# Two transformer layers: forgetting and dilated attention, each followed by an MLP

A Trainium2 kernel in Tile, and a series of changes to it. Each change is traced through the code, then its result is given.

The kernel streams weights as `raw` tiles, splits each into `wh` and `wl` with five slots per tag, and accumulates three matmuls per k step into PSUM banks tagged "acc0", "acc1", "tp" and "sc". The generators in `Jobs` trace the work that follows a product (norms, transposes through DRAM, heads, up projections) between the product's steps, and `pin` holds every engine to the order of the trace at each step. In each MLP the pairs of up chunks listed in `WIDE` are computed by seven block products, woven into the ordinary products at the counts that `wide_slots` yields, with row sums prepared by `token_sums`. Tile supplies the semaphores and gives tiles of one tag their slots in the order of their first writes.

## The inputs

The reference program's inputs, by name, type and shape:

~~~text
x: float32 [1, 256, 2048]
fox_w_in: float32 [1, 2048, 6160]
fox_b_f: float32 [1, 16]
fox_q_gain: float32 [1, 128]
fox_k_gain: float32 [1, 128]
fox_w_out: float32 [1, 2048, 2048]
dil_w_in: float32 [1, 2048, 8192]
dil_q_gain: float32 [1, 3, 128]
dil_k_gain: float32 [1, 3, 128]
dil_w_out: float32 [1, 2048, 2048]
mix_norm_g: float32 [2, 2048]
mlp_norm_g: float32 [2, 2048]
mlp_w_up: float32 [2, 2048, 8192]
mlp_w_down: float32 [2, 8192, 2048]
~~~

## The kernel

This version passes the check below. Parts that the changes do not touch are left out, as marked.

~~~python
import math
from contextlib import ExitStack
import concourse.bass as bass
import concourse.tile as tile
from concourse import mybir
from concourse.masks import make_identity
from concourse._compat import with_exitstack
F32 = mybir.dt.float32
F32R = mybir.dt.float32r
I32 = mybir.dt.int32
AF = mybir.ActivationFunctionType
ALU = mybir.AluOpType
AX = mybir.AxisListType
PSUM = bass.MemoryType.PSUM
P = 128
D = 2048
S = 256
NT = S // P
NC = 512
NX = D // NC
KC = D // P
DFF = 4 * D
FH = 16
DH = 8
EPS = 1e-6
BIG = 1e30
SCALE = 128.0 ** -0.5
DILATION = (1, 4, 16)
SPAN = 128
N_SLOPES = 3 * DH
RAW_BUFS = 5
W_BUFS = 5
W_SUB = 2
RAW_SUB = 2
PARTS = ((0, 12), (12, 16))
OUT_PARTS = ((0, 12), (12, 14), (14, 16))
S_BUFS = 5
LAST_DOWN_PARTS = ((0, 8), (8, 12), (12, 16))
HC = NC // 2
PRODUCTS = (((0, 1, 5), (1, 0, 0)), ((2, 0, 1), (3, 1, 3)), ((4, 0, 2), (5, 1, 6)))
SUM_TAGS = ("kh3", "kl3", "kh4", "kl4", "kh5", "kl5", "q0", "q1", "q2", "qkw0", "qkw1", "qkw2", "pT", "t1")
WIDE = ((1, 0), (2, 0), (2, 2), (3, 0), (3, 2))
WIDE_FROM = 15
UP_ALONE = ((2, 3), (2, 3), (), ())
def wide_slots():
    count = WIDE_FROM
    for b, n in WIDE:
        for pr in range(KC // 2):
            while count % 8 not in (7, 2, 5):
                count += 1
            yield count, (b, n, 0, pr)
            yield count, (b, n, 1, pr)
            yield count + 1, (b, n, 2, pr)
            count += 2
        count += count % 8 != 7
        for pr in range(0, KC // 2, 2):
            yield count, (b, n, 3, pr)
            count += count % 8 != 7 or pr % 4 == 2
        count += 1
class Jobs:
    def __init__(self):
        self.now = 0
        self.live = []
        self.done = set()
        self.running = False
        self.each_step = None
    def spawn(self, gen):
        self.live.append([self.now, None, gen])
        if not self.running:
            self._run()
    def _run(self):
        self.running = True
        for job in list(self.live):
            while job[0] <= self.now and (job[1] is None or job[1] in self.done):
                try:
                    got = next(job[2])
# ... lines 77 to 79 left out
                if isinstance(got, int):
                    job[0], job[1] = self.now + got, None
                    if not got:
                        continue
                else:
                    job[1] = got
        self.running = False
    def tick(self):
        self.now += 1
        self._run()
        self.each_step()
    def reach(self, key):
        self.done.add(key)
        self._run()
    def need(self, key):
        tries = 0
        while key not in self.done:
            self.tick()
            tries += 1
            assert tries < 10000, key
@with_exitstack
def trunk(ctx: ExitStack, tc, x, fox_w_in, fox_b_f, fox_q_gain, fox_k_gain, fox_w_out, dil_w_in,
          dil_q_gain, dil_k_gain, dil_w_out, mix_norm_g, mlp_norm_g, mlp_w_up, mlp_w_down, out):
    nc = tc.nc
    jobs = Jobs()
    pinned = {}
    shift = [0]
    def clear(steps):
        return steps + (jobs.now + steps + 1 + shift[0]) % 2
    def pin():
        traced = nc.cur_bb.bb.instructions
        at = len(traced)
        while at and traced[at - 1] is not pinned["last"]:
            at -= 1
        for i in traced[at:]:
            before = pinned.get(i.engine)
            if before is not None:
                tc.add_manual_dep(
                    i, before.name,
                    mybir.DependencyInfo(mybir.DependencyClass.NoSync, mybir.DependencyReason.DATA),
                    reason="in the order of the trace")
            pinned[i.engine] = i
        pinned["last"] = traced[-1]
    const = ctx.enter_context(tc.tile_pool(name="const", bufs=1))
    act = ctx.enter_context(tc.tile_pool(name="act", bufs=1))
    wpool = ctx.enter_context(tc.tile_pool(name="wpool", bufs=1))
    work = ctx.enter_context(tc.tile_pool(name="work", bufs=1))
    small = ctx.enter_context(tc.tile_pool(name="small", bufs=8))
    dram = ctx.enter_context(tc.tile_pool(name="dram", bufs=1, space=bass.MemoryType.DRAM))
    ps_acc = ctx.enter_context(tc.tile_pool(name="ps_acc", bufs=2, space=PSUM))
    ps_tp = ctx.enter_context(tc.tile_pool(name="ps_tp", bufs=2, space=PSUM))
    ps_sc = ctx.enter_context(tc.tile_pool(name="ps_sc", bufs=2, space=PSUM))
    warm = small.tile([P, 1], F32, tag="warm", name="warm", bufs=1)
    pinned["last"] = nc.gpsimd.memset(warm, 0.0).ins
    jobs.each_step = pin
    ident = const.tile([P, P], F32, name="ident")
    make_identity(nc, ident)
    mhalf = const.tile([P, 8], F32, name="mhalf")
    nc.gpsimd.memset(mhalf, -0.5)
    spare = ps_acc.tile([P, NC], F32, tag="acc0", name="spare")
    zeros = work.tile([P, NC], F32R, tag="w", name="zeros", bufs=6)
    nc.vector.memset(zeros.bitcast(F32), 0.0)
    def wake(times):
        for _ in range(times):
            nc.tensor.matmul(spare, zeros[:, 0:P], zeros, start=True, stop=True)
    wake(7)
    gain = const.tile([P, 4 * KC + 8], F32, name="gain")
    MLP_G, FOX_G, DIL_G = 2 * KC + 8, 2 * KC, 2 * KC + 2
    def gain_rows(name, sources):
        rows = work.tile([2 * KC + 8, P], F32, tag="s", name=name, bufs=S_BUFS)
        at = 0
        for src in sources:
            nc.sync.dma_start(rows[at:at + src.shape[0], :], src)
            at += src.shape[0]
        return rows[0:at, :]
    def gain_columns(name, rows, at):
        n = rows.shape[0]
        ps = ps_tp.tile([P, 512], F32, tag="tp", name=f"ps_{name}")
        nc.tensor.transpose(ps[:, :n], rows, ident[:n, :n])
        nc.vector.tensor_copy(gain[:, at:at + n], ps[:, :n])
    per_chunk = "l (c p) -> (l c) p"
    xt = [act.tile([P, NT, NC], F32, tag=f"x{n}", name=f"x{n}") for n in range(NX)]
    xv = x[0].rearrange("(t p) d -> p t d", p=P)
    bf = const.tile([P, FH], F32, name="bf")
    wfs = work.tile([P, KC, 2 * FH], F32R, tag="t1", name="wfs")
    tables = {}
    def distances():
        di = work.tile([P, 3 * P], I32, tag="s", name="di", bufs=S_BUFS)
        nc.gpsimd.iota(di[:, 0:P], pattern=[[-1, P]], base=0, channel_multiplier=1)
        nc.gpsimd.iota(di[:, P:3 * P], pattern=[[-1, 2 * P]], base=P, channel_multiplier=1)
        return di
    def more_constants():
        yield 5
        wf = work.tile([P, KC, FH], F32, tag="t2", name="wf")
# ... lines 174 to 187 left out
        mask = work.tile([P, 3 * P], F32, tag="t0", name="mask")
# ... lines 189 to 193 left out
    def dilation_tables():
# ... lines 195 to 197 left out
        df = work.tile([P, 3 * P], F32, tag="s", name="df", bufs=S_BUFS)
        nc.vector.tensor_copy(df, di)
        for g, r in enumerate(DILATION):
            t = work.tile([P, 3 * P], F32, tag=f"t{g}", name=f"dist{g}")
            ok = work.tile([P, 3 * P], F32, tag="s", name=f"ok{g}", bufs=S_BUFS)
# ... lines 203 to 206 left out
            if r > 1:
                ri = work.tile([P, 3 * P], I32, tag="s", name=f"ri{g}", bufs=S_BUFS)
# ... lines 209 to 222 left out
    def pair_of(w, r, cols):
        at, pieces = 0, []
        for c, width in cols:
            pieces.append(((slice(0, RAW_SUB), slice(at, at + width)),
                           w[r:r + RAW_SUB * P, c:c + width].rearrange("(c p) n -> p c n", p=P)))
            at += width
        return pieces
    def add(w, rows, cols):
        for r in range(rows[0], rows[1], RAW_SUB * P):
            units.append((len(plan), "rows"))
            plan.append(pair_of(w, r, cols))
            for slot in woven["due"].get(woven["count"], ()):
                add_slot(*slot)
            woven["count"] += 1
    def add_slot(w, c, what, pr):
# ... lines 238 to 250 left out
        units.append((woven["at"] + 1, ("crossed", "differences", "sums")[what]))
    def add_group(*chunks, parts=PARTS):
        for a, b in parts:
            for w, cols in chunks:
                add(w, (a * P, b * P), cols)
    def add_out(w):
        add_group(*((w, [(n * NC, NC)]) for n in range(3)), parts=OUT_PARTS)
        for n in range(3, NX):
            add(w, (0, D), [(n * NC, NC)])
# ... lines 260 to 288 left out
    issued = {}
    def move(dst, src):
        nc.sync.dma_start(dst, src)
    def hold(whole):
        if "paced" in issued:
            nc.gpsimd.memset(whole, 0.0)
    state = {"raw": 0, "split": 0, "done": 0}
    raws, splits = [], []
    def load():
        i = state["raw"]
        if i >= len(plan):
            return
        t = wpool.tile([P, RAW_SUB, NC], F32, tag="raw", name=f"raw{i}", bufs=RAW_BUFS)
        for (k, columns), src in plan[i]:
            hold(t)
            for rows in [slice(x, x + 1) for x in range(RAW_SUB)] if i == 1 else [None]:
                nc.sync.dma_start(t[:, k if rows is None else rows, columns], src if rows is None else src[:, rows])
        raws.append(t)
        state["raw"] += 1
    def split(parts=(slice(0, W_SUB),)):
        i = state["split"]
        if i >= len(units):
            return
        hi = wpool.tile([P, W_SUB, NC], F32R, tag="wh", name=f"wh{i}", bufs=W_BUFS)
        lo = wpool.tile([P, W_SUB, NC], F32R, tag="wl", name=f"wl{i}", bufs=W_BUFS)
        splits.append((hi, lo))
        state["split"] += 1
        for part in parts:
            split_part(i, part)
        if parts:
            next_load()
    def split_part(i, part):
        n, of = units[i]
        raw, (hi, lo) = raws[n], splits[i]
        if of == "crossed":
            quarters[:] = [work.tile([P, RAW_SUB, NC], F32, tag=x, name=f"{x}_{n}", bufs=1) for x in ("sd", "v")]
# ... lines 325 to 333 left out
    def next_load():
        n, of = units[state["split"] - 1]
        spent.update({"rows": (n,), "crossed": (n - 1, n)}.get(of, ()))
        while state["done"] in spent:
            state["done"] += 1
        while state["raw"] < min(len(plan), state["done"] + RAW_BUFS):
            load()
    def in_turn(w, apart=NC // 2):
        return w.rearrange("p (b h n) -> p b n h", n=apart, h=2)
    def by_column(acc, apart=NC // 2):
        return acc.rearrange("p (b n h) -> p b h n", n=apart, h=2)
    def halves(t, apart=NC // 2):
        return t.rearrange("p (b h n) -> p b h n", n=apart, h=2)
    used = [0]
    turn = {"next": 0, "only": None}
    def sums(pool=ps_acc, tag=None):
        if tag is None:
            tag = f"acc{turn['next'] if turn['only'] is None else turn['only']}"
            turn["next"] = 1 - turn["next"]
        return [pool.tile([P, NC], F32, tag=tag, name=f"acc{used[0]}_{t}") for t in range(NT)]
# ... lines 354 to 376 left out
    def product(keys, lhs, post):
        acc = sums()
        at_once = turn["only"] is not None
        product_steps(acc, keys, lhs, range(KC), post if at_once else None)
        if not at_once:
            jobs.spawn(post(acc))
    def in_group(new, steps, posts, parts=PARTS):
        banks = []
        for a, b in parts:
            for n, post in enumerate(posts):
                if a == 0:
                    banks.append(new(n))
                steps(banks[n], range(a, b))
                if b == KC:
                    jobs.spawn(post(banks[n]))
    def last_product(keys, lhs, ready):
        parts = [(0, slice(0, NC)), (1, slice(0, S)), (1, slice(S, NC))]
        acc = sums() + [ps_tp.tile([P, NC], F32, tag="tp", name="last")]
        begin = used[0]
        steps = [(k, x) for k in range(KC // 2) for x in range(len(parts))]
        steps += [(k, x) for x in range(len(parts)) for k in range(KC // 2, KC)]
        for k, x in steps:
            jobs.need(keys(k))
            t, cols = parts[x]
            hi, lo = (in_turn(w[:, k % W_SUB, :])[:, 0, cols.start // 2:cols.stop // 2, :]
                      for w in splits[begin + k // W_SUB])
            ah, al = lhs(k)
            tok = slice(t * P, (t + 1) * P)
            first, last = k == 0, k == KC - 1
            to = acc[x][:, 0:cols.stop - cols.start]
            nc.tensor.matmul(to, ah[:, tok], hi, start=first, stop=False)
            nc.tensor.matmul(to, ah[:, tok], lo, start=False, stop=False)
            nc.tensor.matmul(to, al[:, tok], hi, start=False, stop=last)
            if last:
                ready(to, t, cols)
            if k < KC // 2 and x == len(parts) - 1:
                if k % W_SUB == W_SUB - 1:
                    split()
                jobs.tick()
    hT = {}
    rstd = {}
    def norm_begin(tag):
        rstd[tag] = small.tile([P, NT], F32, tag="rstd", name=f"rstd_{tag}", bufs=2)
        hT[tag] = [None] * (KC // 2)
        return small.tile([P, NT, NX], F32, tag="ssp", name=f"ssp_{tag}", bufs=2)
    def transposed_by_dma(tag, col, n):
        tiles = []
        for t in range(NT):
            if tag != "n2" and n == 2:
                if t == 0:
                    both = work.tile([P, 3, 3 * P], F32, tag="sd", name=f"turned_{tag}_{n}", bufs=1)
                tile_ = both.rearrange("p a b -> p (a b)")[:, t * NC:(t + 1) * NC]
            else:
                tile_ = work.tile([P, NC], F32, tag="w", name=f"turned_{tag}_{n}_{t}", bufs=6)
            blocks = dram.tile([4, 32, 4, P], F32, tag="blocks", name=f"blocks_{tag}_{n}_{t}", bufs=4)
            nc.vector.transpose(tile_.rearrange("p (j b r) -> p b j r", j=4, b=4),
                                xt[n][:, t, :].rearrange("p (b j c) -> p b j c", j=4, c=32))
            for i in range(4):
                move(blocks[:, :, i, :].rearrange("j c x -> c j x"),
                     tile_[32 * i:32 * i + 32].rearrange("p (j x) -> p j x", j=4))
            tiles.append((tile_, blocks))
        yield 3
        for tile_, blocks in tiles:
            move(tile_, blocks.rearrange("j c i x -> (j c) (i x)"))
        yield 11 if n else 9
        for half in range(2):
            pr = n * 2 + half
            both = act.tile([P, 2, 2, S], F32R, tag="hT", name=f"hT_{tag}_{pr}", bufs=KC // 2)
            for i in range(2):
                gc = gain[:, col + pr * 2 + i:col + pr * 2 + i + 1]
                for t in range(NT):
                    src = tiles[t][0].rearrange("p (i b r) -> p b i r", i=4, b=4)[:, half * 2 + i]
                    hi, lo = (both[:, i, x, t * P:(t + 1) * P].rearrange("p (i r) -> p i r", i=4) for x in range(2))
                    nc.scalar.activation(hi, src, AF.Copy, scale=gc)
                    nc.vector.scalar_tensor_tensor(lo, src, gc, hi.bitcast(F32), ALU.mult, ALU.subtract)
            hT[tag][pr] = both
            jobs.done.add((tag, pr))
            yield 1
    def token_sums(tag):
        to = work.tile([P, 4, P], F32, tag="vw", name=f"room_{tag}", bufs=1)
        for pr in range(KC // 2):
            yield (tag, pr)
            yield clear(4)
            whole = hT[tag][pr]
            nc.vector.tensor_add(to.rearrange("p (i t) n -> p i (t n)", i=2), whole[:, :, 0, :].bitcast(F32),
                                 whole[:, :, 1, :].bitcast(F32))
            a12, a22, a11, a21 = (to[:, i, :] for i in range(4))
            nc.vector.tensor_add(a21, a21, a22)
            nc.vector.tensor_sub(a11, a11, a21)
            nc.vector.tensor_add(to[:, 0:2, :], to[:, 0:2, :], a11.unsqueeze(1).to_broadcast([P, 2, P]))
            yield 2
            if pr < KC // 2 - 1:
                split_sums = [[work.tile([P, 4, P], F32R, tag=SUM_TAGS[2 * pr + x], name=f"sums_{tag}_{pr}_{x}", bufs=1)
                               for x in range(2)]]
            else:
                three = [work.tile([P, 3, P], F32R, tag="s", name=f"sums_{tag}_{pr}_{x}", bufs=S_BUFS) for x in range(3)]
                split_sums = [three[0:2], (three[2][:, 0:1, :], three[2][:, 1:2, :])]
            sumT[tag, pr] = tuple([x[:, i, :] for x, _ in parts for i in range(x.shape[1])] for parts in
                                  (split_sums, [pieces[::-1] for pieces in split_sums]))
            at = 0
            spans = []
            for hi, lo in split_sums:
                spans.append(to[:, at:at + hi.shape[1], :])
                nc.scalar.copy(hi, spans[-1])
                at += hi.shape[1]
            yield 1
            for (hi, lo), of in zip(split_sums, spans):
                nc.vector.tensor_sub(lo, of, hi.bitcast(F32))
            jobs.done.add(("sums", tag, pr))
    sumT = {}
    def norm_chain(tag, col, n, ssp, wait, later):
        yield wait
        if tag != "n0":
            yield from transposed_by_dma(tag, col, n)
        else:
            for half in range(2):
                pr = n * 2 + half
                both = act.tile([P, 2, 2, S], F32R, tag="hT", name=f"hT_{tag}_{pr}", bufs=KC // 2)
                for i, (pool, of) in enumerate(((ps_tp, "tp"), (ps_sc, "sc"))):
                    pt = pool.tile([P, S], F32, tag=of, name=f"ptx_{tag}_{pr}_{i}")
                    c = (half * 2 + i) * P
                    for t in range(NT):
                        nc.tensor.transpose(pt[:, t * P:(t + 1) * P], xt[n][:, t, c:c + P], ident)
                    gc = gain[:, col + pr * 2 + i:col + pr * 2 + i + 1]
                    nc.scalar.activation(both[:, i, 0, :], pt, AF.Copy, scale=gc)
                    nc.vector.scalar_tensor_tensor(both[:, i, 1, :], pt, gc, both[:, i, 0, :].bitcast(F32),
                                                   ALU.mult, ALU.subtract)
                hT[tag][pr] = both
                jobs.done.add((tag, pr))
                yield 1 if n < 2 else 2
        yield later
        for t in range(NT):
            junk = work.tile([P, NC], F32, tag="t1" if tag in ("n1", "n3") else "vw", name=f"junk_{tag}_{n}_{t}", bufs=1)
            nc.scalar.activation(junk, xt[n][:, t, :], AF.Square, accum_out=ssp[:, t, n:n + 1])
        jobs.done.add((tag, "n", n))
        if n == NX - 1:
            for m in range(NX):
                yield (tag, "n", m)
            ms = small.tile([P, NT], F32, tag="ms", name=f"ms_{tag}", bufs=2)
            rstd[tag, 2] = small.tile([P, NT], F32, tag="rstd2", name=f"rstd2_{tag}", bufs=2)
            nc.vector.tensor_reduce(ms, ssp, AX.X, ALU.add)
            nc.vector.tensor_scalar(ms, ms, 1.0 / D, EPS, ALU.mult, ALU.add)
            nc.gpsimd.tensor_tensor(rstd[tag], ms, mhalf[:, :NT], ALU.pow)
            yield 2 if tag in ("n1", "n3") else 0
            nc.vector.tensor_mul(rstd[tag, 2], rstd[tag], rstd[tag])
            jobs.done.add((tag, "rstd"))
    def lhs_h(tag):
        def get(k):
            both = hT[tag][k // 2]
            return both[:, k % 2, 0, :], both[:, k % 2, 1, :]
        return get
    def keys_h(tag):
        return lambda k: (tag, k // 2)
    def qk_chain(acc, tag, key, parts):
        yield (tag, "rstd")
        sq = []
        for t in range(NT):
            s = work.tile([P, NC], F32, tag="w", name=f"sq_{key}_{t}", bufs=6)
            nc.scalar.activation(halves(s), by_column(acc[t]), AF.Square, scale=rstd[tag][:, t:t + 1])
            sq.append(s)
        ss = small.tile([P, NT, 4], F32, tag="ss", name=f"ss_{key}")
        for t in range(NT):
            nc.vector.tensor_reduce(ss[:, t, :], sq[t].rearrange("p (h d) -> p h d", h=4), AX.X, ALU.add)
        nc.vector.tensor_scalar(ss, ss, 1.0 / P, EPS, ALU.mult, ALU.add)
        rq = small.tile([P, NT, 4], F32, tag="rq", name=f"rq_{key}")
        nc.gpsimd.tensor_tensor(rq, ss, mhalf.rearrange("p (t h) -> p t h", t=NT), ALU.pow)
        yield 4
        qn, turns = [], []
        for t in range(NT):
            nc.vector.tensor_scalar_mul(rq[:, t, :], rq[:, t, :], rstd[tag][:, t:t + 1])
            q = work.tile([P, 4, P], F32, tag="w", name=f"qn_{key}_{t}", bufs=6)
            nc.vector.tensor_mul(q.rearrange("p (h g) d -> p h g d", h=2),
                                 acc[t].rearrange("p (g d h) -> p h g d", h=2, g=2),
                                 rq[:, t, :].rearrange("p (h g) -> p h g", h=2).unsqueeze(3).to_broadcast([P, 2, 2, P]))
            turned = sq[t].rearrange("p (j h r) -> p j h r", j=4, h=4)
            nc.vector.transpose(turned.rearrange("p j h r -> p h j r"), q.rearrange("p h (j c) -> p h j c", c=32))
            blocks = dram.tile([4, 32, 4, P], F32, tag="blocks", name=f"blocks_{key}_{t}", bufs=4)
            for i in range(4):
                move(blocks[:, :, i, :].rearrange("j c x -> c j x"), sq[t][32 * i:32 * i + 32].rearrange("p (j x) -> p j x", j=4))
            qn.append(q)
            turns.append(blocks)
            yield 2
        yield 1
        for t in range(NT):
            yield 2 * t
            move(qn[t], turns[t].rearrange("j c i x -> (j c) (i x)").rearrange("p (h d) -> p h d", h=4))
        yield clear(6)
        for t in range(NT):
            subs = []
            for n, (c, nh, gcol, (whole, hi, lo)) in enumerate(parts):
                keys = hi.shape[2] == S
                src = qn[t].rearrange("p i (h r) -> p h i r", h=4)[:, c // P:c // P + nh]
                to = sq[0].rearrange("p (n i x) -> p n i x", n=2, i=2)[:, n] if t else whole
                nc.scalar.activation(to.rearrange("p h (i r) -> p h i r", i=4), src, AF.Copy, scale=gain[:, gcol:gcol + 1])
                if t == 0 and not keys:
                    continue
                at = slice(t * P, (t + 1) * P) if keys else slice(0, P)
# ... lines 574 to 581 left out
    def v_chain(acc, tag, key, dst):
        yield (tag, "rstd")
        whole, v_hi, v_lo = dst
        by_rstd = [rstd[tag][:, t:t + 1] for t in range(NT)]
        nc.scalar.activation(halves(v_hi), by_column(acc[0]), AF.Copy, scale=by_rstd[0])
        nc.scalar.activation(halves(whole), by_column(acc[1]), AF.Copy, scale=by_rstd[1])
        yield 1
        nc.vector.scalar_tensor_tensor(halves(v_lo), by_column(acc[0]), by_rstd[0], halves(v_hi).bitcast(F32),
                                       ALU.mult, ALU.subtract)
        jobs.done.add(key)
    oT = {}
    def by_token(po):
        return po[:, 0:S].rearrange("p (n b) -> p b n", b=2)
    def pv(pt_sb, vt, cols, o_hi, o_lo, name, apart):
        for i, c in enumerate(cols):
            if i:
                yield 1
            po = ps_sc.tile([P, 512], F32, tag="sc", name=f"po_{name}_{i}")
# ... lines 600 to 609 left out
    def p_turned(p, name, landing):
        turned = work.tile([P, 4, 3, 32], F32, tag="s", name=f"turned_{name}", bufs=S_BUFS)
        nc.vector.transpose(turned.rearrange("p j b r -> p b j r"), p.rearrange("p (b j c) -> p b j c", b=3, c=32))
        blocks = dram.tile([4, 32, 4, 3 * 32], F32, tag="pblocks", name=f"pblocks_{name}", bufs=4)
        for i in range(4):
            move(blocks[:, :, i, :].rearrange("j c x -> c j x"),
                 turned[32 * i:32 * i + 32].rearrange("p j b r -> p j (b r)"))
        yield 5
        move(turned.rearrange("p i b r -> p (i b r)"), blocks.rearrange("j c i x -> (j c) (i x)"))
        yield clear(landing)
        return turned
    def p_split(turned, name):
        both = work.tile([P, 2, S], F32R, tag="pT", name=f"pT_{name}", bufs=1)
        p_hi, p_lo = both[:, 0], both[:, 1]
        first = turned.rearrange("p i b r -> p b i r")[:, 0:2]
        hi, lo = (x.rearrange("p (b i r) -> p b i r", b=2, i=4) for x in (p_hi, p_lo))
        nc.scalar.copy(hi, first)
        yield 2
        nc.vector.tensor_sub(lo, first, hi.bitcast(F32))
        return p_hi, p_lo, turned[:, :, 2, :]
    def heads_pairs(name, slot):
        whole = work.tile([P, 2, 2, P], F32, tag=f"qkw{slot}", name=f"{name}w", bufs=1)
        q = work.tile([P, 2, 2, P], F32R, tag=f"q{slot}", name=f"{name}q", bufs=1)
        k = [work.tile([P, 2, S], F32R, tag=f"k{x}{slot + 3}", name=f"{name}k{x}", bufs=1) for x in "hl"]
        return (whole[:, 0], q[:, 0], q[:, 1]), (whole[:, 1], *k)
    def values(name):
        whole = work.tile([P, NC], F32, tag="vw", name=f"{name}w", bufs=1)
        both = work.tile([P, 2, NC], F32R, tag="v", name=f"{name}hl", bufs=1)
        return whole, both[:, 0], both[:, 1]
    def scores(ps, t, q, k, i):
        (q_whole, q_hi, q_lo), (k_whole, k_hi, k_lo) = q, k
        if t == 0:
            nc.tensor.matmul(ps[:, 0:P], q_whole[:, i, :], k_whole[:, i, :], start=True, stop=True)
            return
        for x, (a, b) in enumerate(((q_hi, k_hi), (q_hi, k_lo), (q_lo, k_hi))):
            nc.tensor.matmul(ps[:, P:3 * P], a[:, i, :], in_turn(b[:, i, :], P // 2), start=x == 0, stop=x == 2)
    c_q = const.tile([P, NT, FH], F32, name="c_q")
    negc = dram.tile([FH, 3 * P], F32, tag="negc", name="negc", bufs=1)
    def gate(tag):
        pf = ps_sc.tile([2 * FH, 2 * S], F32, tag="sc", name="pf")
        for k in range(KC):
            both = hT[tag][k // 2][:, k % 2]
            nc.tensor.matmul(pf, wfs[:, k, :], both.rearrange("p x s -> p (x s)"), start=k == 0, stop=k == KC - 1)
        jobs.spawn(gate_chain(tag, pf))
    def gate_chain(tag, pf):
        yield (tag, "rstd")
        tri = work.tile([P, P], F32, tag="s", name="tri", bufs=S_BUFS)
# ... lines 657 to 659 left out
        ones = work.tile([P, P], F32, tag="s", name="ones", bufs=S_BUFS)
        nc.gpsimd.memset(ones, 1.0)
        f = work.tile([2 * FH, S], F32, tag="s", name="g_f", bufs=S_BUFS)
# ... lines 663 to 665 left out
        pft = ps_sc.tile([P, NT, 2 * FH], F32, tag="sc", name="pft")
        for t in range(NT):
            nc.tensor.transpose(pft[:, t, :], f[:, t * P:(t + 1) * P], ident[:2 * FH, :2 * FH])
        z = small.tile([P, NT, FH], F32, tag="g_z", name="g_z", bufs=1)
# ... lines 670 to 673 left out
        neg = small.tile([P, NT, FH], F32, tag="g_n", name="g_n", bufs=1)
        nc.vector.tensor_scalar(neg, z, -1.0, None, ALU.mult)
        nc.vector.tensor_tensor(neg, neg, z, ALU.min)
        e = small.tile([P, NT, FH], F32, tag="g_e", name="g_e", bufs=1)
        nc.scalar.activation(e, neg, AF.Exp)
        yield 1
        u = small.tile([P, NT, FH], F32, tag="g_u", name="g_u", bufs=1)
# ... lines 681 to 683 left out
        u2 = small.tile([P, NT, FH], F32, tag="g_u2", name="g_u2", bufs=1)
        nc.vector.tensor_mul(u2, u, u)
        s = small.tile([P, NT, FH], F32, tag="g_s", name="g_s", bufs=1)
# ... lines 687 to 691 left out
        lf = small.tile([P, NT, FH], F32, tag="g_lf", name="g_lf", bufs=1)
        nc.vector.scalar_tensor_tensor(lf, s, -2.0, z, ALU.mult, ALU.add)
        yield 10
        pc = ps_sc.tile([P, NT, FH], F32, tag="sc", name="pc")
# ... lines 696 to 700 left out
        pct = ps_sc.tile([FH, S], F32, tag="sc", name="pct")
        for t in range(NT):
            nc.tensor.transpose(pct[:, t * P:(t + 1) * P], c_q[:, t, :], ident)
        ct = work.tile([FH, 3 * P], F32, tag="s", name="g_ct", bufs=S_BUFS)
# ... lines 705 to 708 left out
    def fox_head(j, hh, qT, kT, vt):
# ... lines 710 to 717 left out
        bias = work.tile([P, 3 * P], F32, tag="bias", name=f"bias{h}", bufs=2)
# ... lines 719 to 725 left out
        ps = ps_sc.tile([P, 512], F32, tag="sc", name=f"sc_f{h}")
        for t in range(NT):
            scores(ps, t, qT[hh // 2], kT[hh // 2], hh % 2)
        s = work.tile([P, 3 * P], F32, tag="s", name=f"s_f{h}", bufs=S_BUFS)
        nm = small.tile([P, NT], F32, tag="nm", name=f"nm_f{h}")
        den = small.tile([P, NT], F32, tag="den", name=f"den_f{h}")
# ... lines 732 to 749 left out
        if ("f", j) not in oT:
            oT["f", j] = tuple(
                act.tile([P, 4, S], F32R, tag=f"aT{x}", name=f"oTf{x}_{h}", bufs=KC // 4) for x in "hl")
# ... lines 753 to 755 left out
    def dil_head(q4, i, qTs, kTs, vt):
# ... lines 757 to 760 left out
        s = work.tile([P, 3, 3 * P], F32, tag="sd", name=f"sd{h}", bufs=1)
        for g in range(3):
            yield ("table", g)
            ps = ps_sc.tile([P, 512], F32, tag="sc", name=f"sc_d{h}_{g}")
# ... lines 765 to 770 left out
        nm = small.tile([P, NT], F32, tag="nm", name=f"nm_d{h}")
        den = small.tile([P, NT], F32, tag="den", name=f"den_d{h}")
# ... lines 773 to 781 left out
        p = work.tile([P, 3 * P], F32, tag="s", name=f"p_d{h}", bufs=S_BUFS)
# ... lines 783 to 790 left out
        if ("d", q4) not in oT:
            oT["d", q4] = tuple(
                act.tile([P, 4, S], F32R, tag=f"aT{x}", name=f"oTd{x}_{h}", bufs=KC // 4) for x in "hl")
# ... lines 794 to 800 left out
            def heads_post(g):
                return lambda acc: qk_chain(acc, tag, ("dqk", q4, g),
                                            [(0, 2, DIL_G + g, qTs[g]), (2 * P, 2, DIL_G + 3 + g, kTs[g])])
            def value_post(acc):
                return v_chain(acc, tag, ("dv", q4), vt)
# ... lines 806 to 814 left out
    def add_chain(acc, n, then, ready, scale, late):
        yield scale and (scale, "rstd") or 0
        for t in range(NT):
            at = halves(xt[n][:, t, :])
            if late:
                for h in range(2):
                    of, bufs = ("bias", 2) if t == 0 else (("t0", "t2")[h], 1)
                    y = work.tile([P, HC], F32, tag=of, name=f"y_{scale}_{n}_{t}_{h}_{used[0]}", bufs=bufs)
                    nc.scalar.activation(y, by_column(acc[t])[:, 0, h, :], AF.Copy, scale=rstd[scale, 2][:, t:t + 1])
                    nc.gpsimd.dma_start(xt[n][:, t, h * HC:h * HC + HC], y, accum_op=ALU.add)
                continue
            if scale:
                nc.vector.scalar_tensor_tensor(at, by_column(acc[t]), rstd[scale, 2][:, t:t + 1], at, ALU.mult, ALU.add)
            else:
                nc.vector.tensor_add(at, at, by_column(acc[t]))
            if ready is not None:
                ready(n, t)
        if then is not None:
            jobs.spawn(then(n))
        yield 0
    def final_add(n, tag):
        def ready(acc, t, cols):
            at = halves(xt[n][:, t, :])[:, 0, :, cols.start // 2:cols.stop // 2]
            sums = acc.rearrange("p (n h) -> p h n", h=2)
            nc.vector.scalar_tensor_tensor(at, sums, rstd[tag, 2][:, t:t + 1], at, ALU.mult, ALU.add)
            dst = out[0][t * P:(t + 1) * P, n * NC:(n + 1) * NC].rearrange("p (h n) -> p h n", h=2)
            (nc.scalar if cols.start else nc.sync).dma_start(dst[:, :, cols.start // 2:cols.stop // 2], at)
        return ready
    def out_proj(keys, lhs, then=None, ready=None, scale=None, group=0, parts=OUT_PARTS, late=False):
        posts = [lambda acc, n=n: add_chain(acc, n, then, ready, scale, late) for n in range(NX)]
        if group:
            in_group(lambda n: sums(*(() if n < 2 else (ps_sc, "sc") if scale else (ps_tp, "tp"))),
                     lambda acc, ks: product_steps(acc, keys(0), lhs, ks), posts[0:group], parts)
        for n in range(group, NX):
            if ready is not None and n == NX - 1:
                last_product(keys(n), lhs, final_add(n, scale))
            else:
                product(keys(n), lhs, posts[n])
    def store(n, t):
        nc.sync.dma_start(out[0][t * P:(t + 1) * P, n * NC:(n + 1) * NC], xt[n][:, t, :])
    def up_chain(acc, key, n, aT):
        yield 0
        rows = [work.tile([P, NC], F32, tag="w", name=f"a_{key}_{n}_{t}", bufs=6) for t in range(NT)]
        for t in range(NT):
            nc.scalar.activation(halves(rows[t]), by_column(acc[t]), AF.Relu)
        yield clear(1)
        def squared(t):
            nc.scalar.activation(rows[t], rows[t], AF.Square)
            return rows[t]
        yield from turn_up(squared, key, n, aT)
    def turn_up(squared, key, n, aT, free=None, behind=None):
        rows = [squared(t) for t in range(NT)]
        yield 2
        held, tiles = [], []
        def write(t):
            for i in range(4):
                move(held[t][:, :, i, :].rearrange("j c x -> c j x"),
                     tiles[t][32 * i:32 * i + 32].rearrange("p (j x) -> p j x", j=4))
        for t in range(NT):
            tiles.append(work.tile([P, NC], F32, tag="w", name=f"turned_{key}_{n}_{t}", bufs=6))
            held.append(dram.tile([4, 32, 4, P], F32, tag="held", name=f"held_{key}_{n}_{t}", bufs=16))
            nc.vector.transpose(tiles[t].rearrange("p (j b r) -> p b j r", j=4, b=4),
                                rows[t].rearrange("p (b j c) -> p b j c", j=4, c=32))
            if t:
# ... lines 879 to 885 left out
        for t in range(NT):
            yield 1
            back.append(work.tile([P, NC], F32, tag="w", name=f"back_{key}_{n}_{t}", bufs=6))
            move(back[t], held[t].rearrange("j c i x -> (j c) (i x)"))
        yield clear(6)
        if free:
            yield free
        if behind:
            yield behind
        hi, lo = (act.tile([P, 4, S], F32R, tag=f"aT{x}", name=f"aT{x}_{key}_{n}", bufs=KC // 4) for x in "hl")
        jobs.done.add((key, "room", n))
        parts = []
        for t in range(NT):
            src = back[t].rearrange("p (i b r) -> p b i r", i=4, b=4)
            ah, al = (x[:, :, t * P:(t + 1) * P].rearrange("p b (i r) -> p b i r", i=4) for x in (hi, lo))
            nc.scalar.copy(ah, src)
            parts.append((al, src, ah))
            if t:
                al, src, ah = parts[t - 1]
                nc.vector.tensor_sub(al, src, ah.bitcast(F32))
            yield 1
        al, src, ah = parts[-1]
        nc.vector.tensor_sub(al, src, ah.bitcast(F32))
        aT[n] = (hi, lo)
        jobs.done.add((key, n))
    def wide_chain(banks, tag, b, n, aT):
        key = f"{tag}a{b}"
        yield 0
        tiles = [work.tile([P, NC], F32, tag="w" if i != 1 else "vw", name=f"c_{key}_{n}_{i}", bufs=6 if i != 1 else 1)
                 for i in range(3)]
        c12, c21, c22 = (halves(x) for x in tiles)
        p1, p3, p7, p5, p6, p4 = (by_column(x) for x in banks)
        nc.scalar.copy(c12, p1)
        yield 1
        nc.vector.tensor_sub(c12, c12, p6)
# ... lines 921 to 926 left out
        nc.vector.tensor_add(c21, p4, c21)
        yield clear(1)
        def squared(*rows):
            def of(t):
                for f in (AF.Relu, AF.Square):
                    nc.scalar.activation(rows[t], rows[t], f)
                return rows[t]
            return of
        jobs.spawn(turn_up(squared(tiles[0], tiles[2]), key, n + 1, aT, (tag, "free", b - 1, n + 1), (key, "room", n)))
        yield (key, "crossed", n)
        first = work.tile([P, NC], F32, tag="w", name=f"c_{key}_{n}_3", bufs=6)
# ... lines 938 to 959 left out
    def mlp(tag, **after):
        aTs = [{} for b in range(4)]
        banks = []
        def one(b, n, what, pr):
            if pr == 0 and what in (0, 2):
                pools = ((ps_acc, f"acc{1 - turn['only']}"),) if what else ((ps_tp, "tp"), (ps_sc, "sc"))
                banks[2 * what:] = [pool.tile([P, NC], F32, tag=of, name=f"wide_{tag}_{b}_{n}_{of}{i}")
# ... lines 967 to 969 left out
            def then():
                if what == 2 and pr == KC // 2 - 1:
                    jobs.spawn(wide_chain(list(banks), tag, b, n, aTs[b]))
                if what == 3 and pr == KC // 2 - 2:
                    jobs.reach((f"{tag}a{b}", "crossed", n))
# ... lines 975 to 989 left out
            def chunks(n):
                def at(k):
                    if n == NX - 1:
                        jobs.done.add((tag, "free", b, k // 4 - 1))
                    return key, k // 4
                return at
# ... lines 996 to 1001 left out
        woven["do"] = None
    def normed(tag, col, wait=lambda n: 2, later=lambda n: 2):
        ssp = norm_begin(tag)
        return lambda n: norm_chain(tag, col, n, ssp, wait(n), later(n))
    first = normed("n0", 0, lambda n: (0, 3, 5, 9)[n], lambda n: (13, 12, 9, 7)[n])
    first_raw = wpool.tile([P, RAW_SUB, NC], F32, tag="raw", name="raw0", bufs=RAW_BUFS)
    first_w = fox_w_in[0][0:RAW_SUB * P, 0:NC].rearrange("(c p) n -> p c n", p=P)
    nc.scalar.dma_start(first_raw[:, 0, :], first_w[:, 0, :])
    nc.scalar.activation(warm, warm, AF.Exp)
    def load_x(n, lo=0, hi=NC):
        hold(xt[n])
        nc.sync.dma_start(xt[n][:, :, lo:hi], xv[:, :, n * NC + lo:n * NC + hi])
# ... lines 1014 to 1082 left out
_INS = ["x", "fox_w_in", "fox_b_f", "fox_q_gain", "fox_k_gain", "fox_w_out", "dil_w_in", "dil_q_gain",
        "dil_k_gain", "dil_w_out", "mix_norm_g", "mlp_norm_g", "mlp_w_up", "mlp_w_down"]
_OUTS = [((1, 256, 2048), "float32")]
def kernel(**inputs):
# ... lines 1087 to 1093 left out
    for name in _INS:
        a = _np.ascontiguousarray(inputs[name])
        arrays[f"in_{name}_dram"] = a
        args.append(nc.dram_tensor(f"in_{name}_dram", a.shape, _mybir.dt.from_np(a.dtype), kind="ExternalInput").ap())
    for i, (shape, dtype) in enumerate(_OUTS):
        dt = _mybir.dt.from_np(_np.dtype(dtype))
        args.append(nc.dram_tensor(f"out_{i}_dram", shape, dt, kind="ExternalOutput").ap())
# ... lines 1101 to 1106 left out
~~~

## The check

Each version is built for the chip and then run in the instruction-level simulator with its race detector on. The run must end, and the outputs must be finite and agree with the reference within bounds. A version can fail by a data race (a PSUM bank conflict among them), a semaphore race, a deadlock, NaN or inf, wrong values, a read of memory that it has not written, or a refusal by the build. The simulator fills memory that was never written with NaN and refuses most reads of bytes that still belong to an earlier tile. Tile gives a tile its slot at its first write; tiles of one tag take their slots in the order in which the code first writes them, while other ready work may be reordered; a deadlock over slots is found when the kernel is built.

## Change 1, to the kernel above

~~~diff
--- before.py
+++ after.py
@@ -46,7 +46,7 @@
     count = WIDE_FROM
     for b, n in WIDE:
         for pr in range(KC // 2):
-            while count % 8 not in (7, 2, 5):
+            while count % 8 not in ((7, 3) if (b, n) == WIDE[0] and pr < 5 else (7, 2, 5)):
                 count += 1
             yield count, (b, n, 0, pr)
             yield count, (b, n, 1, pr)
@@ -442,6 +442,21 @@
         for half in range(2):
             pr = n * 2 + half
             both = act.tile([P, 2, 2, S], F32R, tag="hT", name=f"hT_{tag}_{pr}", bufs=KC // 2)
+            if tag != "n2":
+                whole = room_of(tag, pr)
+                for i in range(2):
+                    gc = gain[:, col + pr * 2 + i:col + pr * 2 + i + 1]
+                    for t in range(NT):
+                        src = tiles[t][0].rearrange("p (i b r) -> p b i r", i=4, b=4)[:, half * 2 + i]
+                        nc.scalar.activation(whole[:, 2 * i + t, :].rearrange("p (i r) -> p i r", i=4), src, AF.Copy, scale=gc)
+                hi, lo = (both[:, :, x, :] for x in range(2))
+                whole = whole.rearrange("p (i t) n -> p i (t n)", i=2)
+                nc.scalar.copy(hi, whole)
+                nc.vector.tensor_sub(lo, whole, hi.bitcast(F32))
+                hT[tag][pr] = both
+                jobs.done.add((tag, pr))
+                yield 1
+                continue
             for i in range(2):
                 gc = gain[:, col + pr * 2 + i:col + pr * 2 + i + 1]
                 for t in range(NT):
@@ -452,35 +467,33 @@
             hT[tag][pr] = both
             jobs.done.add((tag, pr))
             yield 1
+    rooms = {}
+    def room_of(tag, pr):
+        if pr < KC // 2 - 1:
+            hi, lo = (work.tile([P, 4, P], F32R, tag=SUM_TAGS[2 * pr + x], name=f"sums_{tag}_{pr}_{x}", bufs=1)
+                      for x in range(2))
+            rooms[tag, pr] = lo.bitcast(F32), [(hi, lo)]
+        else:
+            room = work.tile([P, 4, P], F32, tag="vw", name=f"room_{tag}", bufs=1)
+            *most, rest = (work.tile([P, 3, P], F32R, tag="s", name=f"sums_{tag}_{pr}_{x}", bufs=S_BUFS) for x in range(3))
+            rooms[tag, pr] = room, [most, (rest[:, 0:1, :], rest[:, 1:2, :])]
+        return rooms[tag, pr][0]
     def token_sums(tag):
-        to = work.tile([P, 4, P], F32, tag="vw", name=f"room_{tag}", bufs=1)
         for pr in range(KC // 2):
             yield (tag, pr)
             yield clear(4)
-            whole = hT[tag][pr]
-            nc.vector.tensor_add(to.rearrange("p (i t) n -> p i (t n)", i=2), whole[:, :, 0, :].bitcast(F32),
-                                 whole[:, :, 1, :].bitcast(F32))
+            to, halves_of = rooms[tag, pr]
             a12, a22, a11, a21 = (to[:, i, :] for i in range(4))
             nc.vector.tensor_add(a21, a21, a22)
             nc.vector.tensor_sub(a11, a11, a21)
             nc.vector.tensor_add(to[:, 0:2, :], to[:, 0:2, :], a11.unsqueeze(1).to_broadcast([P, 2, P]))
             yield 2
-            if pr < KC // 2 - 1:
-                split_sums = [[work.tile([P, 4, P], F32R, tag=SUM_TAGS[2 * pr + x], name=f"sums_{tag}_{pr}_{x}", bufs=1)
-                               for x in range(2)]]
-            else:
-                three = [work.tile([P, 3, P], F32R, tag="s", name=f"sums_{tag}_{pr}_{x}", bufs=S_BUFS) for x in range(3)]
-                split_sums = [three[0:2], (three[2][:, 0:1, :], three[2][:, 1:2, :])]
-            sumT[tag, pr] = tuple([x[:, i, :] for x, _ in parts for i in range(x.shape[1])] for parts in
-                                  (split_sums, [pieces[::-1] for pieces in split_sums]))
-            at = 0
-            spans = []
-            for hi, lo in split_sums:
-                spans.append(to[:, at:at + hi.shape[1], :])
-                nc.scalar.copy(hi, spans[-1])
-                at += hi.shape[1]
+            sumT[tag, pr] = [[x[:, i, :] for x in parts for i in range(x.shape[1])] for parts in zip(*halves_of)]
+            spans = [to] if len(halves_of) == 1 else [to[:, 0:3, :], to[:, 3:4, :]]
+            for (hi, _), of in zip(halves_of, spans):
+                nc.scalar.copy(hi, of)
             yield 1
-            for (hi, lo), of in zip(split_sums, spans):
+            for (hi, lo), of in zip(halves_of, spans):
                 nc.vector.tensor_sub(lo, of, hi.bitcast(F32))
             jobs.done.add(("sums", tag, pr))
     sumT = {}
@@ -506,7 +519,8 @@
                 yield 1 if n < 2 else 2
         yield later
         for t in range(NT):
-            junk = work.tile([P, NC], F32, tag="t1" if tag in ("n1", "n3") else "vw", name=f"junk_{tag}_{n}_{t}", bufs=1)
+            junk = work.tile([P, NC], F32, tag="vw" if tag in ("n0", "n2") else "t1" if n < 3 else "w",
+                             name=f"junk_{tag}_{n}_{t}", bufs=6 if tag in ("n1", "n3") and n == 3 else 1)
             nc.scalar.activation(junk, xt[n][:, t, :], AF.Square, accum_out=ssp[:, t, n:n + 1])
         jobs.done.add((tag, "n", n))
         if n == NX - 1:
~~~

The change lets token_sums work in place on FP32 rows that transposed_by_dma leaves in room_of tiles, moves the last junk to "w", and shifts the slots of wide_slots. Two things are to be checked: whether every "t1" junk is written before room_of's "t1" tile is first written, and whether the shifted slots leave tiles, PSUM banks and aT inputs available when the woven products and down projections need them.

`SUM_TAGS[13]` is "t1", the `lo` tile of pr = 6, which `room_of` hands to the chain of n = 3. The junk left in "t1" belongs to n below 3, has one writer and no reader, and comes from chains spawned before that one. This place stops nothing.

The new residues give the first pair 15, 19, 23, 27, 31, 34, 37, 39, and every later pair moves too. The fifth pair runs from 127 to 146, so its last what-2 slot is 147. Six up chunks outside `WIDE` make 48 counts and three down projections 96, so the final down starts at 144. `LAST_DOWN_PARTS` gives chunk 0 four pairs; chunk 1 opens at 148.

There `sums()` wants both slots of the "acc" tag that `one` took for what 2. p6 frees one; p4 still holds the other, because `wide_chain`, spawned at 147, yields before `nc.vector.tensor_add(c21, p4, c21)`. TensorE stops at the second tile. Five `wh` tiles go on waiting for their readers, the next split waits for `wh`, the next load for `raw`, and p4's add lies behind that split in the pinned trace. The circle is closed.

Verdict: it deadlocks.

Result: the version deadlocked.

~~~text
DeadlockException: Deadlock detected!
Tile wh417_9022 (needed by I-9024, InstTensorCopy from kernel.py::328) is waiting for a slot of tag 'wh' of pool 'wpool' (bufs=5); all of that tag's slots are held by wh412_8940, wh413_8952, wh414_8964, wh415_8982, wh416_8998.
Tile acc412_1_9007 (needed by I-9011, InstMatmult from kernel.py::363) is waiting for a slot of tag 'acc0' of pool 'ps_acc' (bufs=2); all of that tag's slots are held by acc412_0_9006, wide_n1_3_2_acc01_8329.
Tile raw382_9026 (needed by I-9027, InstDMACopy from kernel.py::305) is waiting for a slot of tag 'raw' of pool 'wpool' (bufs=5); all of that tag's slots are held by raw377_8944, raw378_8956, raw379_8968, raw380_8986, raw381_9002.
If the tiles on a line above must be live at the same time, raise bufs= for their tag or give some of them another tag.
[cut]
~~~

## Change 2, to the kernel above

~~~diff
--- before.py
+++ after.py
@@ -40,23 +40,18 @@
 PRODUCTS = (((0, 1, 5), (1, 0, 0)), ((2, 0, 1), (3, 1, 3)), ((4, 0, 2), (5, 1, 6)))
 SUM_TAGS = ("kh3", "kl3", "kh4", "kl4", "kh5", "kl5", "q0", "q1", "q2", "qkw0", "qkw1", "qkw2", "pT", "t1")
 WIDE = ((1, 0), (2, 0), (2, 2), (3, 0), (3, 2))
-WIDE_FROM = 15
+WIDE_AT = ((15, 19, 23, 26, 29, 31, 34, 37, 39, 39, 40, 41), (43, 45, 47, 50, 53, 55, 58, 61, 63, 63, 64, 65),
+           (69, 71, 74, 77, 79, 82, 85, 87, 90, 91, 92, 93), (95, 98, 101, 103, 106, 109, 111, 114, 117, 118, 119, 119),
+           (122, 125, 127, 130, 133, 135, 138, 141, 143, 143, 144, 145))
 UP_ALONE = ((2, 3), (2, 3), (), ())
 def wide_slots():
-    count = WIDE_FROM
-    for b, n in WIDE:
+    for (b, n), at in zip(WIDE, WIDE_AT):
         for pr in range(KC // 2):
-            while count % 8 not in (7, 2, 5):
-                count += 1
-            yield count, (b, n, 0, pr)
-            yield count, (b, n, 1, pr)
-            yield count + 1, (b, n, 2, pr)
-            count += 2
-        count += count % 8 != 7
+            yield at[pr], (b, n, 0, pr)
+            yield at[pr], (b, n, 1, pr)
+            yield at[pr] + 1, (b, n, 2, pr)
         for pr in range(0, KC // 2, 2):
-            yield count, (b, n, 3, pr)
-            count += count % 8 != 7 or pr % 4 == 2
-        count += 1
+            yield at[KC // 2 + pr // 2], (b, n, 3, pr)
 class Jobs:
     def __init__(self):
         self.now = 0
~~~

The change replaces the counting rule in wide_slots with the table WIDE_AT, which moves the slots of the first wide pair and one slot of the second. Two things are to be checked: whether quarters ("sd", "v") are never first written while a turned tile in "sd" still has readers later in the trace, and whether every what-3 slot follows the wide_chain copy of p1.

A "crossed" unit makes `quarters` under "sd" and "v", one slot each. The first crossed slot in `WIDE_AT` is 15, the value of `WIDE_FROM`, so the first claim on "sd" keeps its place behind the turned tile of n = 2. The pair's later crossed slots go from 18, 21, 23, 26, 29, 31, 34 to 19, 23, 26, 29, 31, 34, 37, and the second pair's first from 42 to 43. None is earlier. Each sums unit stands one count after its crossed unit, and the closest crossed slots are two apart, so the old quarters are read out before they are claimed again.

`wide_chain` is spawned with what 2 of pr = 7, at 38, 62, 88, 115 and 142. It passes `yield 0` without a tick, since `_run` continues on zero, and traces `nc.scalar.copy(c12, p1)` in that step. The first what-3 slots are 39, 63, 90, 117 and 143, all later, so Tile orders their writes behind that read. The last pair's row is unchanged, so its banks are read out before the final down wants them.

Verdict: it passes the check.

Result: the version passed the check.

## Change 3, to the kernel above

~~~diff
--- before.py
+++ after.py
@@ -46,7 +46,7 @@
     count = WIDE_FROM
     for b, n in WIDE:
         for pr in range(KC // 2):
-            while count % 8 not in (7, 2, 5):
+            while count % 8 not in ((7, 3) if (b, n) == WIDE[0] and pr < 5 else (7, 2, 5)):
                 count += 1
             yield count, (b, n, 0, pr)
             yield count, (b, n, 1, pr)
~~~

The change gives the first five slots of the first wide pair a different residue rule in wide_slots, so those slots but for the first, and the ones counted after them, move. Two things are to be checked: whether the last wide pair still finishes before the final down projection needs its banks and aT tiles, and whether quarters never claim "sd" while a turned tile there awaits later reads.

The final down projection is preceded by 48 counts of up chunks outside `WIDE` and three downs of 32, so it starts at 144. Its first part in `LAST_DOWN_PARTS`, (0, 8), gives four counts to each chunk, and chunk 1 opens at 148 with `sums()` on the "acc" tag that `one` took for what 2, a tag of two slots. The first pair now sits at 15, 19, 23, 27, 31, 34, 37, 39, and the counts carried on put the fifth pair's crossed slots at 127 to 146. Its last what-2 slot is 147.

`wide_chain` is spawned there, copies p1, yields, subtracts p6 and only later reads p4. One slot of that tag goes to chunk 1's first tile; p4 holds the other. TensorE waits for it, so the five `wh` tiles from chunk 1 on keep their slots. The next split waits for `wh`, the next load for one of five `raw` slots, and the add that frees p4 is traced behind that split. Nothing moves.

The quarters are no fault: the first crossed slot stays at 15, and each sums unit precedes the next crossed one.

Verdict: it deadlocks.

Result: the version deadlocked.

~~~text
DeadlockException: Deadlock detected!
Tile wh417_9046 (needed by I-9048, InstTensorCopy from kernel.py::328) is waiting for a slot of tag 'wh' of pool 'wpool' (bufs=5); all of that tag's slots are held by wh412_8964, wh413_8976, wh414_8988, wh415_9006, wh416_9022.
Tile acc412_1_9031 (needed by I-9035, InstMatmult from kernel.py::363) is waiting for a slot of tag 'acc0' of pool 'ps_acc' (bufs=2); all of that tag's slots are held by acc412_0_9030, wide_n1_3_2_acc01_8353.
Tile raw382_9050 (needed by I-9051, InstDMACopy from kernel.py::305) is waiting for a slot of tag 'raw' of pool 'wpool' (bufs=5); all of that tag's slots are held by raw377_8968, raw378_8980, raw379_8992, raw380_9010, raw381_9026.
If the tiles on a line above must be live at the same time, raise bufs= for their tag or give some of them another tag.
[cut]
~~~

## Change 4, on top of change 2

~~~diff
--- before.py
+++ after.py
@@ -40,8 +40,8 @@
 PRODUCTS = (((0, 1, 5), (1, 0, 0)), ((2, 0, 1), (3, 1, 3)), ((4, 0, 2), (5, 1, 6)))
 SUM_TAGS = ("kh3", "kl3", "kh4", "kl4", "kh5", "kl5", "q0", "q1", "q2", "qkw0", "qkw1", "qkw2", "pT", "t1")
 WIDE = ((1, 0), (2, 0), (2, 2), (3, 0), (3, 2))
-WIDE_AT = ((15, 19, 23, 26, 29, 31, 34, 37, 39, 39, 40, 41), (43, 45, 47, 50, 53, 55, 58, 61, 63, 63, 64, 65),
-           (69, 71, 74, 77, 79, 82, 85, 87, 90, 91, 92, 93), (95, 98, 101, 103, 106, 109, 111, 114, 117, 118, 119, 119),
+WIDE_AT = ((15, 19, 23, 27, 31, 34, 37, 39, 41, 42, 42, 43), (45, 47, 50, 53, 55, 58, 61, 63, 66, 67, 67, 68),
+           (71, 74, 77, 79, 82, 85, 87, 90, 93, 93, 94, 95), (98, 101, 103, 106, 109, 111, 114, 117, 119, 119, 120, 120),
            (122, 125, 127, 130, 133, 135, 138, 141, 143, 143, 144, 145))
 UP_ALONE = ((2, 3), (2, 3), (), ())
 def wide_slots():
@@ -49,7 +49,7 @@
         for pr in range(KC // 2):
             yield at[pr], (b, n, 0, pr)
             yield at[pr], (b, n, 1, pr)
-            yield at[pr] + 1, (b, n, 2, pr)
+            yield at[pr] + (2 if at[pr] == WIDE_AT[0][0] else 1), (b, n, 2, pr)
         for pr in range(0, KC // 2, 2):
             yield at[KC // 2 + pr // 2], (b, n, 3, pr)
 class Jobs:
~~~

The change moves most slots of the first four wide pairs later in WIDE_AT and puts the first pair's opening what-2 slot two counts after its crossed slot. Two things are to be checked: whether quarters and the wh and wl splits stay in matching order across that wider gap, and whether the later slots leave wide_chain its banks and aT rooms before the down projections need them.

Only the first pair's pr = 0 has `at[pr]` equal to 15, so only its sums unit moves two counts away, to 17. `add` and `add_slot` append to `units` in count order: crossed, differences, rows of 16, rows of 17, sums, rows of 18 and 19, crossed. `split` takes `wh` and `wl` by unit number, so the two row units in the gap rotate through the five slots in turn. The crossed unit marks both its raws as spent, so no `raw` slot waits for the sums. The quarters are last read at 17 and claimed again at 19.

The last what-2 slots are 40, 64, 91, 118, 142, and the first what-3 slots 41, 66, 93, 119, 143, each behind the copy of p1. What 3 ends at 43, 68, 95, 120, and the next pairs open at 45, 71, 98, 122. Down projections of blocks 1, 2 and 3 start at 80, 112 and 144. The last pair keeps its row: p4 is in hand from 142, while the final down's second chunk opens at 148. Wide rooms in aT follow their `free` keys, whatever the slots.

Verdict: it passes the check.

Result: the version passed the check.

## Change 5, to the kernel above

~~~diff
--- before.py
+++ after.py
@@ -868,8 +868,8 @@
         held, tiles = [], []
         def write(t):
             for i in range(4):
-                move(held[t][:, :, i, :].rearrange("j c x -> c j x"),
-                     tiles[t][32 * i:32 * i + 32].rearrange("p (j x) -> p j x", j=4))
+                nc.gpsimd.dma_start(held[t][:, :, i, :].rearrange("j c x -> c j x"),
+                                    tiles[t][32 * i:32 * i + 32].rearrange("p (j x) -> p j x", j=4))
         for t in range(NT):
             tiles.append(work.tile([P, NC], F32, tag="w", name=f"turned_{key}_{n}_{t}", bufs=6))
             held.append(dram.tile([4, 32, 4, P], F32, tag="held", name=f"held_{key}_{n}_{t}", bufs=16))
~~~

The change issues the writes of the held blocks in turn_up from the gpsimd queue instead of through move on nc.sync. Two things are to be checked: whether the pinned gpsimd order lets each write wait for its transpose without holding back work that the transpose depends on, and whether the reads into back on nc.sync wait for all four held writes to land.

`write(t)` reads `tiles[t]`, whose writer is the `nc.vector.transpose` in the loop. What that transpose needs (the activations that fill `rows`, the matmuls behind the banks, their splits and raw loads, any gpsimd power or memset those use) is traced earlier. `pin` ties gpsimd instructions in trace order, so a write that waits holds back gpsimd work traced after it and what needs that work or the write, and nothing ahead of the transpose depends on that. The `held` tiles are in the pool `dram`, two per chunk. The copy is FP32 to FP32, which the gpsimd queue carries as it stands.

The four transfers, i from 0 to 3, together fill one `held[t]`, and `move(back[t], ...)` reads the whole of it. Tile records each write against the tile and makes the read on nc.sync wait for all four. The Trainium skill's page on DMA says that queues do not order transfers and that the full semaphore count means the data has landed, so the changed queue loses no order.

Verdict: it passes the check.

Result: the version passed the check.

## Change 6, to the kernel above

~~~diff
--- before.py
+++ after.py
@@ -442,6 +442,24 @@
         for half in range(2):
             pr = n * 2 + half
             both = act.tile([P, 2, 2, S], F32R, tag="hT", name=f"hT_{tag}_{pr}", bufs=KC // 2)
+            if tag != "n2":
+                if n == NX - 1:
+                    yield ("sums", tag, half)
+                room = rooms[tag, pr] = room_for(f"{tag}_{pr}", pr)
+                for i in range(2):
+                    gc = gain[:, col + pr * 2 + i:col + pr * 2 + i + 1]
+                    for t in range(NT):
+                        src = tiles[t][0].rearrange("p (i b r) -> p b i r", i=4, b=4)[:, half * 2 + i]
+                        nc.scalar.activation(room[i][:, t, :].rearrange("p (i r) -> p i r", i=4), src, AF.Copy, scale=gc)
+                of = [(both[:, i, 1, :], room[i].rearrange("p t n -> p (t n)"), both[:, i, 0, :]) for i in range(2)]
+                for _, whole, hi in of:
+                    nc.scalar.copy(hi, whole)
+                for lo, whole, hi in of:
+                    nc.vector.tensor_sub(lo, whole, hi.bitcast(F32))
+                hT[tag][pr] = both
+                jobs.done.add((tag, pr))
+                yield 1
+                continue
             for i in range(2):
                 gc = gain[:, col + pr * 2 + i:col + pr * 2 + i + 1]
                 for t in range(NT):
@@ -452,36 +470,38 @@
             hT[tag][pr] = both
             jobs.done.add((tag, pr))
             yield 1
+    rooms = {}
+    def room_for(name, pr):
+        if pr == 4 or pr == 5:
+            both = work.tile([P, 2, 2, P], F32, tag="vw" if pr == 4 else "t1", name=f"room_{name}", bufs=1)
+            return both[:, 0], both[:, 1]
+        tags = {2: ("bias", "bias"), 3: ("t0", "t2")}.get(pr, ("s", "s"))
+        return [work.tile([P, 2, P], F32, tag=of, name=f"room_{name}_{i}", bufs={"s": S_BUFS, "bias": 2}.get(of, 1))
+                for i, of in enumerate(tags)]
     def token_sums(tag):
-        to = work.tile([P, 4, P], F32, tag="vw", name=f"room_{tag}", bufs=1)
         for pr in range(KC // 2):
             yield (tag, pr)
-            yield clear(4)
-            whole = hT[tag][pr]
-            nc.vector.tensor_add(to.rearrange("p (i t) n -> p i (t n)", i=2), whole[:, :, 0, :].bitcast(F32),
-                                 whole[:, :, 1, :].bitcast(F32))
-            a12, a22, a11, a21 = (to[:, i, :] for i in range(4))
+            yield clear(2)
+            first, second = rooms[tag, pr]
+            a22, a11, a21 = first[:, 1, :], second[:, 0, :], second[:, 1, :]
             nc.vector.tensor_add(a21, a21, a22)
             nc.vector.tensor_sub(a11, a11, a21)
-            nc.vector.tensor_add(to[:, 0:2, :], to[:, 0:2, :], a11.unsqueeze(1).to_broadcast([P, 2, P]))
-            yield 2
+            nc.vector.tensor_add(first, first, a11.unsqueeze(1).to_broadcast([P, 2, P]))
+            yield 1
             if pr < KC // 2 - 1:
-                split_sums = [[work.tile([P, 4, P], F32R, tag=SUM_TAGS[2 * pr + x], name=f"sums_{tag}_{pr}_{x}", bufs=1)
-                               for x in range(2)]]
+                hi, lo = (work.tile([P, 4, P], F32R, tag=SUM_TAGS[2 * pr + x], name=f"sums_{tag}_{pr}_{x}", bufs=1)
+                          for x in range(2))
+                of = [(hi[:, 0:2], lo[:, 0:2], first), (hi[:, 2:4], lo[:, 2:4], second)]
             else:
-                three = [work.tile([P, 3, P], F32R, tag="s", name=f"sums_{tag}_{pr}_{x}", bufs=S_BUFS) for x in range(3)]
-                split_sums = [three[0:2], (three[2][:, 0:1, :], three[2][:, 1:2, :])]
-            sumT[tag, pr] = tuple([x[:, i, :] for x, _ in parts for i in range(x.shape[1])] for parts in
-                                  (split_sums, [pieces[::-1] for pieces in split_sums]))
-            at = 0
-            spans = []
-            for hi, lo in split_sums:
-                spans.append(to[:, at:at + hi.shape[1], :])
-                nc.scalar.copy(hi, spans[-1])
-                at += hi.shape[1]
+                hi, lo, last = (work.tile([P, 3, P], F32R, tag="s", name=f"sums_{tag}_{pr}_{x}", bufs=S_BUFS) for x in range(3))
+                of = [(hi[:, 0:2], lo[:, 0:2], first), (hi[:, 2:3], lo[:, 2:3], second[:, 0:1]),
+                      (last[:, 0:1], last[:, 1:2], second[:, 1:2])]
+            sumT[tag, pr] = [[x[:, i, :] for x in parts for i in range(x.shape[1])] for parts in list(zip(*of))[0:2]]
+            for hi, _, whole in of:
+                nc.scalar.copy(hi, whole)
             yield 1
-            for (hi, lo), of in zip(split_sums, spans):
-                nc.vector.tensor_sub(lo, of, hi.bitcast(F32))
+            for hi, lo, whole in of:
+                nc.vector.tensor_sub(lo, whole, hi.bitcast(F32))
             jobs.done.add(("sums", tag, pr))
     sumT = {}
     def norm_chain(tag, col, n, ssp, wait, later):
@@ -506,7 +526,8 @@
                 yield 1 if n < 2 else 2
         yield later
         for t in range(NT):
-            junk = work.tile([P, NC], F32, tag="t1" if tag in ("n1", "n3") else "vw", name=f"junk_{tag}_{n}_{t}", bufs=1)
+            junk = work.tile([P, NC], F32, tag="vw" if tag in ("n0", "n2") else "w", name=f"junk_{tag}_{n}_{t}",
+                             bufs=1 if tag in ("n0", "n2") else 6)
             nc.scalar.activation(junk, xt[n][:, t, :], AF.Square, accum_out=ssp[:, t, n:n + 1])
         jobs.done.add((tag, "n", n))
         if n == NX - 1:
~~~

The change stores scaled FP32 rows in room_for tiles under several existing tags, has token_sums combine them in place, and moves the n1 and n3 junk to "w". Two things are to be checked: whether the "s" rooms and the last pair's three sum tiles fit S_BUFS with releases earlier in the trace, and whether the rooms in "bias", "t0", "t1", "t2" and "vw" meet no tile still needed.

Rooms 0 and 1 take two "s" tiles each, four of `S_BUFS = 5`. The chain of n = 3 runs `yield ("sums", tag, half)` before rooms 6 and 7, so room 6 is traced after the last `tensor_sub` on room 0, and room 7 after that on room 1. Those keys need only pr 0 and 1, which the chain of n = 0 makes, so the wait cannot turn back on n = 3. `token_sums` goes through pr in order. At pr = 7 room 6 has been read out, and room 7 with `hi`, `lo` and `last` makes 2 + 3 = 5.

The chains follow out-projection products whose 16 k steps read every head's `oT`, so the heads' reads of "bias", "t0", "t1", "t2" and "vw" come earlier. Room 2 takes both "bias" slots, room 3 "t0" and "t2", room 4 "vw", room 5 "t1". The next "t1" tile is the `lo` of pr 6, traced by the same loop after pr 5 is finished. The n1 and n3 junk, which would fall between, is in "w", with one writer and no reader.

Verdict: it passes the check.

Result: the version passed the check.

## Change 7, on top of change 6

~~~diff
--- before.py
+++ after.py
@@ -40,23 +40,18 @@
 PRODUCTS = (((0, 1, 5), (1, 0, 0)), ((2, 0, 1), (3, 1, 3)), ((4, 0, 2), (5, 1, 6)))
 SUM_TAGS = ("kh3", "kl3", "kh4", "kl4", "kh5", "kl5", "q0", "q1", "q2", "qkw0", "qkw1", "qkw2", "pT", "t1")
 WIDE = ((1, 0), (2, 0), (2, 2), (3, 0), (3, 2))
-WIDE_FROM = 15
+WIDE_AT = ((15, 19, 23, 27, 31, 34, 37, 39, 41, 42, 42, 43), (45, 47, 50, 53, 55, 58, 61, 63, 66, 67, 67, 68),
+           (71, 74, 77, 79, 82, 85, 87, 90, 93, 93, 94, 95), (98, 101, 103, 106, 109, 111, 114, 117, 119, 119, 120, 120),
+           (122, 125, 127, 130, 133, 135, 138, 141, 143, 143, 144, 145))
 UP_ALONE = ((2, 3), (2, 3), (), ())
 def wide_slots():
-    count = WIDE_FROM
-    for b, n in WIDE:
+    for (b, n), at in zip(WIDE, WIDE_AT):
         for pr in range(KC // 2):
-            while count % 8 not in (7, 2, 5):
-                count += 1
-            yield count, (b, n, 0, pr)
-            yield count, (b, n, 1, pr)
-            yield count + 1, (b, n, 2, pr)
-            count += 2
-        count += count % 8 != 7
+            yield at[pr], (b, n, 0, pr)
+            yield at[pr], (b, n, 1, pr)
+            yield at[pr] + (2 if at[pr] == WIDE_AT[0][0] else 1), (b, n, 2, pr)
         for pr in range(0, KC // 2, 2):
-            yield count, (b, n, 3, pr)
-            count += count % 8 != 7 or pr % 4 == 2
-        count += 1
+            yield at[KC // 2 + pr // 2], (b, n, 3, pr)
 class Jobs:
     def __init__(self):
         self.now = 0
@@ -97,6 +92,7 @@
             self.tick()
             tries += 1
             assert tries < 10000, key
+        if tries: print('NEED', key, tries, self.now)
 @with_exitstack
 def trunk(ctx: ExitStack, tc, x, fox_w_in, fox_b_f, fox_q_gain, fox_k_gain, fox_w_out, dil_w_in,
           dil_q_gain, dil_k_gain, dil_w_out, mix_norm_g, mlp_norm_g, mlp_w_up, mlp_w_down, out):
@@ -481,13 +477,13 @@
     def token_sums(tag):
         for pr in range(KC // 2):
             yield (tag, pr)
-            yield clear(2)
+            yield clear(2 if pr < 4 else 6)
             first, second = rooms[tag, pr]
             a22, a11, a21 = first[:, 1, :], second[:, 0, :], second[:, 1, :]
             nc.vector.tensor_add(a21, a21, a22)
             nc.vector.tensor_sub(a11, a11, a21)
             nc.vector.tensor_add(first, first, a11.unsqueeze(1).to_broadcast([P, 2, P]))
-            yield 1
+            yield 1 if pr < 4 else 3
             if pr < KC // 2 - 1:
                 hi, lo = (work.tile([P, 4, P], F32R, tag=SUM_TAGS[2 * pr + x], name=f"sums_{tag}_{pr}_{x}", bufs=1)
                           for x in range(2))
@@ -889,8 +885,8 @@
         held, tiles = [], []
         def write(t):
             for i in range(4):
-                move(held[t][:, :, i, :].rearrange("j c x -> c j x"),
-                     tiles[t][32 * i:32 * i + 32].rearrange("p (j x) -> p j x", j=4))
+                nc.gpsimd.dma_start(held[t][:, :, i, :].rearrange("j c x -> c j x"),
+                                    tiles[t][32 * i:32 * i + 32].rearrange("p (j x) -> p j x", j=4))
         for t in range(NT):
             tiles.append(work.tile([P, NC], F32, tag="w", name=f"turned_{key}_{n}_{t}", bufs=6))
             held.append(dram.tile([4, 32, 4, P], F32, tag="held", name=f"held_{key}_{n}_{t}", bufs=16))
~~~

The change puts the wide slots in a table, delays token_sums for later pairs, prints waits in need, and issues held writes from gpsimd. Two things are to be checked: whether the pinned gpsimd order lets every held write proceed without blocking work it depends on, and whether the delayed token_sums release their rooms in "s", "vw" and "t1" before later tiles in the trace need those slots.

Each held write is traced after the transpose that fills its tile. That transpose's own sources, from the activations back to the raw loads and any gpsimd step they use, are traced before it. With gpsimd pinned to the trace, a waiting write delays gpsimd work traced later and what needs that work or the write, none of which the transpose needs. The `held` tiles are in the pool `dram`, two per chunk. The `print` in `need` issues no instruction.

For pr from 4 on, `clear(6)` gives six or seven steps and the next yield three, so rooms 4 to 7 stay longer. Rooms 6 and 7 wait on the sums of pr 0 and 1, whose delays stay `clear(2)` and 1, so "s" holds at most two rooms, then room 7 with three sum tiles: five of five. "t1" goes from room 5 to the `lo` of pr 6 inside one loop, which has finished pr 5 by then. "vw" is next claimed by `wide_chain`, spawned with the what-2 slot of pr = 7 at count 40. That slot multiplies the sums of pr 7, and the loop makes those after it has read out room 4.

Verdict: it passes the check.

Result: the version passed the check.
